# A change to a kernel

A Trainium2 kernel in Tile. Each change is traced through the code before it is run; then its result is given, and at the end why.

## The inputs

From the reference program:

~~~python
D_MODEL = 1024
BATCH = 1
SEQ = 256
DEPTH = 4
DEC_BATCH = 1
DEC_SEQ = 64
PAST_LEN = 256
CHUNK = 64
N_MIXERS = 3
N_RET = (DEPTH + 2) // 3
N_POOL = (DEPTH + 1) // 3
N_ATT = DEPTH // 3
D_FF = 2816
EPS = 1e-6
RET_HEADS = 4
RET_DK = D_MODEL // RET_HEADS
RET_DV = 2 * D_MODEL // RET_HEADS
ROPE_BASE = 10000.0
POOL_WINDOWS = (2, 4, 8, 16)
POOL_GROUPS = 4
POOL_GC = D_MODEL // POOL_GROUPS
POOL_BUF = 15
ATT_HEADS = 16
ATT_HD = D_MODEL // ATT_HEADS
LEFT_CHUNKS = 8
BAND_ROWS = LEFT_CHUNKS * CHUNK
REL_MIN = -(CHUNK - 1)
REL_MAX = 256
REL_SIZE = REL_MAX - REL_MIN + 1
NEG_INF = -1e30
kernel_name = 'hybrid_streaming_encoder_step'
F32 = jnp.float32
_drawn_inputs = setup_inputs
def setup_inputs(seed: int = 0) -> dict:
    key = jax.random.key(seed)
    ks = jax.random.split(key, 26)
    def nrm(k, shape, scale):
        return jax.random.normal(k, shape, F32) * scale
    wc = min(BAND_ROWS, PAST_LEN)
    d = D_MODEL
    return {
        'x_prompt': nrm(ks[0], (BATCH, SEQ, d), 1.0),
        'x_sample': nrm(ks[1], (DEC_BATCH, DEC_SEQ, d), 1.0),
        'c_prompt': nrm(ks[2], (BATCH, d), 1.0),
        'c_sample': nrm(ks[3], (DEC_BATCH, d), 1.0),
        'state_ret': nrm(ks[4], (N_RET, DEC_BATCH, RET_HEADS, RET_DK, RET_DV), 0.5),
        'state_pool': nrm(ks[5], (N_POOL, DEC_BATCH, POOL_BUF, d), 1.0),
        'cache_att_k': nrm(ks[6], (N_ATT, DEC_BATCH, wc, ATT_HEADS, ATT_HD), 1.0),
        'cache_att_v': nrm(ks[7], (N_ATT, DEC_BATCH, wc, ATT_HEADS, ATT_HD), 1.0),
        'norm_g': 1.0 + nrm(ks[8], (DEPTH, 3, d), 0.02),
        'ada_w': nrm(ks[9], (DEPTH, d, 9 * d), 0.5 * d ** -0.5),
        'ada_b': nrm(ks[10], (DEPTH, 9 * d), 0.02),
        'ffn1_w_in': nrm(ks[11], (DEPTH, d, 2 * D_FF), d ** -0.5),
        'ffn1_w_out': nrm(ks[12], (DEPTH, D_FF, d), D_FF ** -0.5),
        'ffn2_w_in': nrm(ks[13], (DEPTH, d, 2 * D_FF), d ** -0.5),
        'ffn2_w_out': nrm(ks[14], (DEPTH, D_FF, d), D_FF ** -0.5),
        'ret_w_in': nrm(ks[15], (N_RET, d, 6 * d), d ** -0.5),
        'ret_w_out': nrm(ks[16], (N_RET, 2 * d, d), (2 * d) ** -0.5),
        'ret_gn_g': 1.0 + nrm(ks[17], (N_RET, RET_HEADS, RET_DV), 0.02),
        'pool_w': nrm(ks[18], (N_POOL, POOL_GROUPS, POOL_GC, POOL_GC), POOL_GC ** -0.5),
        'pool_b': nrm(ks[19], (N_POOL, d), 0.02),
        'pool_scale': 1.0 + nrm(ks[20], (N_POOL, d), 0.02),
        'att_w_qkv': nrm(ks[21], (N_ATT, d, 3 * d), d ** -0.5),
        'att_w_o': nrm(ks[22], (N_ATT, d, d), d ** -0.5),
        'att_q_g': 1.0 + nrm(ks[23], (N_ATT, ATT_HD), 0.02),
        'att_k_g': 1.0 + nrm(ks[24], (N_ATT, ATT_HD), 0.02),
        'att_rel_bias': nrm(ks[25], (N_ATT, ATT_HEADS, REL_SIZE), 0.5),
    }
def setup_inputs(seed=0):
    import zlib
    import numpy as np
    out = dict(_drawn_inputs(seed))
    spreads = {}
    factors = {'cache_att_k': 2.8, 'ret_gn_g': 8.0, 'pool_b': 4.746, 'pool_scale': 8.0, 'att_q_g': 8.0}
    for name, (base, spread) in spreads.items():
        noise = np.random.default_rng([zlib.crc32(name.encode()), seed]).standard_normal(out[name].shape)
        drawn = base * np.exp(spread * noise) if base else spread * noise
        out[name] = __import__('jax').numpy.asarray(drawn.astype(out[name].dtype))
    for name, factor in factors.items():
        out[name] = (out[name] * factor).astype(out[name].dtype)
    return out
~~~

## The kernel

This version passes the check below. Parts that the changes do not touch are left out, as marked.

~~~python
import heapq
from collections import deque
from contextlib import ExitStack
import numpy as np
import concourse.bass as bass
import concourse.tile as tile
from concourse import mybir
from concourse._compat import with_exitstack
F32 = mybir.dt.float32
F32R = mybir.dt.float32r
I32 = mybir.dt.int32
AF = mybir.ActivationFunctionType
ALU = mybir.AluOpType
AX = mybir.AxisListType
PSUM = bass.MemoryType.PSUM
P = 128
D = 1024
KT = D // P
NP_, NS = 256, 64
NT = NP_ + NS
SEQS = ((0, NP_), (NP_, NT))
TOKT = ((0, 128), (128, 256), (256, 320))
NB = NT + 2
NPOOL = NB + 16
DEPTH = 4
DFF = 2816
FT = DFF // P
EPS = 1e-6
RH, RDK, RDV = 4, 256, 512
WINDOWS = (2, 4, 8, 16)
NBUF = 15
NPAIR = 8
HD = 64
REL_MIN, REL_MAX = -63, 256
NEG = -1e30
GAMMA = [1.0 - 2.0 ** (-5.0 - h) for h in range(RH)]
SUBS = []
for _i in range(DEPTH):
    SUBS += [("ffn1", _i), (("ret", "pool", "att")[_i % 3], _i), ("ffn2", _i)]
PE_STEP=1
ROOM_IN = {"ffn": 0.4, "ret": 0.1, "poo": 0.0, "att": 0.0}
# ... lines 42 to 47 stand in the diff
    out = []
    if kind in ("ffn1", "ffn2"):
        wi, wo = kind + "_w_in", kind + "_w_out"
        for m in range(FT):
            for kt in range(KT):
                out.append((wi, layer, kt, m * P))
                out.append((wi, layer, kt, DFF + m * P))
        for m in range(KT):
            for kt in range(FT):
                out.append((wo, layer, kt, m * P))
    elif kind == "ret":
        for h in range(RH):
            for base, n, w in ((0, 2, RDK), (D, 2, RDK), (2 * D, 4, RDV), (4 * D, 4, RDV)):
                for m in range(n):
                    for kt in range(KT):
                        out.append(("ret_w_in", j, kt, base + h * w + m * P))
        out += [("ret_w_out", j, kt, m * P) for m, kt in out_order(4 * RH, 12)]
    elif kind == "pool":
        for g in range(4):
            for kt in range(2):
                for m in range(2):
                    out.append(("pool_w", (j, g), kt, m * P))
    else:
        for hp, part in att_columns():
            for base in ((0, D), (2 * D,))[part]:
                for kt in range(KT):
                    out.append(("att_w_qkv", j, kt, base + hp * P))
        out += [("att_w_o", j, kt, m * P) for m, kt in out_order(NPAIR, 6)]
    return out
def out_order(nk, early):
    out = [(m, kt) for kts in (range(early), range(early, nk)) for m in range(4) for kt in kts]
    return out + [(m, kt) for m in range(4, KT) for kt in range(nk)]
def att_columns():
    late = (NPAIR - 3, NPAIR - 2, NPAIR - 1)
    out = []
    for hp in range(NPAIR):
        out += [(hp, 0)] if hp in late else [(hp, 0), (hp, 1)]
    return out + [(hp, 1) for hp in late]
def chunk_starts(subs):
    starts, n = [], 0
    for kind, layer in subs:
        starts.append(n)
        n += len(sub_tiles(kind, layer)) // 8
    return starts, n
def ada_plan(subs):
    starts, total = chunk_starts(subs)
    due, room = {}, [0.0] * total
    for n, (kind, layer) in enumerate(subs):
# ... lines 96 to 108 left out
    for v in order:
        if got[due[v] - 2] >= done + KT:
            for t in range(KT):
                done += 1
                c = max(1, int(np.searchsorted(got, done - 1e-6)) - 1)
                plan.setdefault(c, []).append(("d", v, t))
        else:
            on_pe.append(v)
    at = 1.0
    for i, v in enumerate(on_pe):
        rest = min((due[u] - 2 - at) / (KT / PE_STEP * (k + 1)) for k, u in enumerate(on_pe[i:]))
        for kt in range(0, KT, PE_STEP):
            plan.setdefault(int(at), []).append(("a", v, kt))
            at += max(0.0, rest)
    return plan
def ada_layout(subs):
    return {v: what for todo in ada_plan(subs).values() for what, v, _ in todo} | {0: "a", 1: "a"}
class Consts:
    def __init__(self):
        self.at, self.parts, self.n = {}, [], 0
    def add(self, name, a):
        a = np.asarray(a, np.float32).reshape(P, -1)
        self.at[name] = (self.n, self.n + a.shape[1])
        self.parts.append(a)
        self.n += a.shape[1]
def constants():
    c = Consts()
    c.add("ident", np.eye(P))
# ... lines 137 to 139 left out
    c.add("blk", blk)
    c.add("ones", np.ones((P, 1)))
    own = (np.arange(P) >= NP_ - NPOOL + P) & (np.arange(P) < NT - NPOOL + P)
    c.add("own", own)
    c.add("rest", ~own)
    return c
def tables():
    c = Consts()
    half = RDK // 2
    inv = np.float32(10000.0) ** (-np.arange(half, dtype=np.float32) / np.float32(half))
    ang = np.arange(NT, dtype=np.float32)[None, :] * inv.astype(np.float32)[:, None]
    c.add("cos", np.cos(ang.astype(np.float64)))
    c.add("sin", np.sin(ang.astype(np.float64)))
# ... lines 153 to 156 left out
    c.add("dec", dec)
    kd = np.stack([g[:, :, 0] ** (255 - np.arange(P)[:, None]), g[:, :, 0] ** (127 - np.arange(P)[:, None]),
                   g[:, :, 0] ** np.maximum(63 - np.arange(P)[:, None], 0)], axis=2) / 16.0
    c.add("kdec", kd)
    c.add("qdec", np.broadcast_to(g ** (np.arange(NS) + 1.0)[None, None, :], (P, RH, NS)))
    return c
def windows():
    out = np.zeros((P, 4, 448))
    for g, w in enumerate(WINDOWS):
# ... lines 166 to 170 left out
        for i in range(NS):
            c = 384 + i
            for p in range(i - w + 1, i + 1):
                row = first + NP_ + p if p >= 0 else first + NB + NBUF + p
# ... lines 175 to 177 left out
CONSTS, TABLES = constants(), tables()
class Stream:
    def __init__(self, k, subs):
        self.k, self.nc = k, k.nc
        self.plan = ada_plan(subs)
        _, self.total = chunk_starts(subs)
# ... lines 184 to 186 left out
        for n in range(self.total):
            todo = self.plan.get(n, [])
            if n + AHEAD < self.total:
                self.units.append(("m", n + AHEAD))
# ... lines 191 to 196 left out
        for _ in range(NRAW):
            self.load()
    def load(self):
# ... lines 200 to 203 left out
        t = self.k.raw.tile([P, 1024], F32, tag="raw", name="raw")
        src = self.k.wmain[u[1]] if u[0] == "m" else self.k.wada[u[1], u[2]]
        self.nc.sync.dma_start(out=t, in_=src)
        self.loaded.append((u, t))
# ... lines 208 to 211 left out
    def split_hi(self, c):
        if c < self.total:
            t = self.take(("m", c))
            hi = self.k.split.tile([P, 1024], F32R, tag="hi", name="hi")
            self.nc.scalar.activation(out=hi, in_=t, func=AF.Copy)
            self.split_t[c] = [hi, t]
    def split_lo(self, c):
        if c < self.total:
            hi, t = self.split_t[c]
            lo = self.k.split.tile([P, 1024], F32R, tag="lo", name="lo")
            self.nc.vector.tensor_tensor(out=lo, in0=t, in1=hi.bitcast(F32), op=ALU.subtract)
            self.load()
            self.split_t[c][1] = lo
    def next_tile(self):
        return self.next_tiles(1)
    def next_tiles(self, n):
# ... lines 228 to 242 left out
        hi, lo = self.split_t[self.chunk]
        s = slice(self.pos * P, (self.pos + n) * P)
        self.pos += n
        return hi[:, s], lo[:, s]
class Kernel:
    def __init__(self, ctx, tc, a, subs):
        self.tc, self.nc, self.a = tc, tc.nc, a
        self.subs = subs
# ... lines 251 to 264 stand in the diff
            t = one.tile(shape, F32, tag=name, name=name)
            self.nc.sync.dma_start(out=t, in_=a[name])
            return t
        nc = self.nc
        self.ct = load("ct", [P, KT, 2])
        self.x = load("xt", [P, KT, NT])
# ... lines 271 to 275 left out
        def load_late():
            tab = load("tab", [P, TABLES.n])
            self.vecs = load("vecs", [P, 52])
            def const(name, *dims):
                lo, hi = TABLES.at[name]
                ap = tab[:, lo:hi]
# ... lines 282 to 284 left out
            self.qdec = const("qdec", RH, NS)
# ... lines 286 to 288 left out
        self.xh = one.tile([P, KT, NPOOL], F32R, tag="xh", name="xh")
        self.xl = one.tile([P, KT, NPOOL], F32R, tag="xl", name="xl")
        self.rx = one.tile([P, NPOOL], F32, tag="rx", name="rx")
        self.acc = one.tile([P, 384], F32, tag="acc", name="acc")
        self.cpad = one.tile([P, KT, 32], F32, tag="cpad", name="cpad")
        nc.vector.memset(self.rx, 1.0)
        nc.vector.memset(self.acc, 0.0)
        nc.vector.memset(self.cpad, 0.0)
        self.modv = {}
        self.ada_ps = None
    def mm3(self, out, hi, lo, xh, xl, start, stop):
        t = self.nc.tensor
# ... lines 301 to 319 stand in the diff
        v = self.nc.vector
        y = self.small.tile([P, n], F32, tag=f"y{n}", name="y")
        hm = self.small.tile([P, n], F32, tag=f"hm{n}", name="hm")
        t = self.small.tile([P, n], F32, tag=f"nt{n}", name="nt")
        v.tensor_scalar(out=y.bitcast(I32), in0=m.bitcast(I32), scalar1=-0.5, scalar2=1597463007.0,
                        op0=ALU.mult, op1=ALU.add)
        v.tensor_scalar(out=hm, in0=m, scalar1=-0.5, scalar2=None, op0=ALU.mult)
        for _ in range(3):
            v.tensor_tensor(out=t, in0=y, in1=hm, op=ALU.mult)
            v.tensor_tensor(out=t, in0=t, in1=y, op=ALU.mult)
            v.scalar_tensor_tensor(out=y, in0=t, scalar=1.5, in1=y, op0=ALU.add, op1=ALU.mult)
        return y
    def at(self, delay, f):
        self.queued += 1
        heapq.heappush(self.queue, (self.now + delay, self.queued, f))
    def after_norm(self, delay, f):
        self.at(max(delay, self.rx_at - self.now), f)
# ... lines 337 to 343 left out
    def ada_pe(self, v, kts):
        nc = self.nc
        for kt in kts:
# ... lines 347 to 353 left out
        if kts[-1] == KT - 1:
            tr = self.small.tile([P, KT, 32], F32, tag="adat", name="adat", bufs=1)
# ... lines 356 to 358 left out
    def ada_dve(self, v, i):
# ... lines 360 to 363 left out
        for s in range(2):
            nc.vector.scalar_tensor_tensor(out=self.junk, in0=t, scalar=1.0, in1=self.cb[:, s], op0=ALU.mult,
                                           op1=ALU.mult, accum_out=self.modv[v][:, i, s:s + 1])
# ... lines 367 to 369 left out
    def ada_end(self, v, o, src):
# ... lines 371 to 373 left out
        tt.tensor_tensor(out=o, in0=src, in1=self.ada_b[:, v].to_broadcast(dims), op=ALU.add)
        kind = self.subs[n][0]
        if what == 1:
            tt.scalar_tensor_tensor(out=o, in0=o, scalar=1.0, in1=self.norm_g[:, n].to_broadcast(dims),
                                    op0=ALU.add, op1=ALU.mult)
        elif what == 2 and kind in ("ffn1", "ffn2"):
            tt.tensor_scalar(out=o, in0=o, scalar1=0.5, scalar2=None, op0=ALU.mult)
        self.modv[v] = o
    def operand_hi(self, n, t):
        g = self.modv[3 * n + 1]
        for s, (b, e) in enumerate(SEQS):
            self.nc.scalar.activation(out=self.xh[:, t, b:e], in_=self.x[:, t, b:e], func=AF.Copy,
                                      scale=g[:, t, s:s + 1])
    def operand_lo(self, n, t):
        g = self.modv[3 * n + 1]
        for s, (b, e) in enumerate(SEQS):
            self.nc.vector.scalar_tensor_tensor(
# ... lines 391 to 397 stand in the diff
        if t:
            self.nc.vector.tensor_tensor(out=self.acc[:, 0:NT], in0=self.acc[:, 0:NT], in1=sq[:, 0:NT], op=ALU.add)
    def shift_columns(self, n):
        nc = self.nc
        b = self.modv[3 * n]
        nc.scalar.activation(out=self.xh[:, :, NT:NB], in_=b, func=AF.Copy)
        nc.vector.tensor_tensor(out=self.xl[:, :, NT:NB], in0=b, in1=self.xh[:, :, NT:NB].bitcast(F32), op=ALU.subtract)
    def rstd(self, cols):
        ps = self.wk.tile([P, 512], F32, tag="wk", name="stat")
        for k, (b, e) in enumerate(cols):
            self.nc.tensor.matmul(out=ps[:, k:k + 1], lhsT=self.acc[:, b:e], rhs=self.ones, start=True, stop=True)
        m = self.small.tile([P, 3], F32, tag="m3", name="m3")
        self.nc.vector.tensor_scalar(out=m, in0=ps[:, 0:3], scalar1=1.0 / D, scalar2=EPS, op0=ALU.mult, op1=ALU.add)
        return self.rsqrt(m, 3)
    def begin(self):
        nc = self.nc
        st = {}
        def stat():
            st["y"] = self.rstd(tuple((P * k, P * k + P) for k in range(3)))
        def spread():
            y = st["y"]
            ps = self.wk.tile([P, 512], F32, tag="wk", name="rps")
            for k, (b, e) in enumerate(TOKT):
                nc.tensor.matmul(out=ps[:, b:e], lhsT=y[:, k:k + 1].to_broadcast([P, P]), rhs=self.ident[:, 0:e - b],
                                 start=True, stop=True)
            nc.vector.tensor_copy(out=self.rx[:, 0:NT], in_=ps[:, 0:NT])
        self.at(5, stat)
        self.at(8, spread)
        self.rx_at = self.now + 8
    def residual(self, n, m, ps, gain=None):
        nc = self.nc
        self.finish_operand()
        g = self.modv[3 * n + 2] if gain is None else gain
        for s, (b, e) in enumerate(SEQS):
            nc.vector.scalar_tensor_tensor(out=self.x[:, m, b:e], in0=ps[:, b:e], scalar=g[:, m, s:s + 1],
                                           in1=self.x[:, m, b:e], op0=ALU.mult, op1=ALU.add)
        self.after_residual(n, m)
    def after_residual(self, n, m):
# ... lines 436 to 439 left out
        sq = self.square(m)
        def rest():
            self.operand_lo(n + 1, m)
            self.add_square(m, sq)
        self.unfinished = rest
        if m == KT - 1:
            self.finish_operand()
        else:
            self.at(1, self.finish_operand)
    def finish_operand(self):
        f, self.unfinished = self.unfinished, None
        if f is not None:
            f()
    def project(self, ps, ncol=NB):
# ... lines 454 to 491 stand in the diff
                    if n + 1 < len(self.subs):
                        self.shift_columns(n + 1)
# ... lines 494 to 500 stand in the diff
        with self.tc.tile_pool(name=f"ret{n}", bufs=2) as rp:
            y1 = [None] * (4 * RH)
            self.begin()
            for h in range(RH):
                self.retention_head(rp, j, h, y1)
            self.out_projection(n, 4 * RH, 12, y1)
    def retention_head(self, rp, j, h, y1):
        nc, a = self.nc, self.a
        q, k, v, g, o, on = [], [], [], [], [], []
# ... lines 510 to 526 stand in the diff
            v_(out=r0, in0=r0, in1=r1, op=ALU.subtract)
            v_(out=z0, in0=z0, in1=self.sin, op=ALU.mult)
            v_(out=z1, in0=z1, in1=self.cos, op=ALU.mult)
            v_(out=r1, in0=z0, in1=z1, op=ALU.add)
            z[:] = [r0, r1]
        def halves(t):
            return ((0, P, 0),) if t < 2 else ((0, NS, 0), (0, NS, NS))
        def k_rows(ts):
            ps = wk()
            for i, t in enumerate(ts):
# ... lines 537 to 540 left out
            for i, t in enumerate(ts):
                for b, e, o in halves(t):
                    nc.scalar.activation(out=kd[o:o + e, t, :], in_=ps[b:e, 256 * i:256 * i + 256], func=AF.Copy,
                                         scale=self.kdec[b:e, h, t:t + 1])
        def v_rows(t):
            b, e = TOKT[t]
            ps = wk()
            for i in range(4):
                nc.tensor.transpose(out=ps[0:e - b, P * i:P * i + P], in_=v[i][:, b:e], identity=self.ident)
            for b, e, o in halves(t):
                nc.scalar.activation(out=vt[o:o + e, t, :], in_=ps[b:e, :], func=AF.Copy)
        def scores():
            ps = wk()
            for out, kb, ke, qb, qe in ((ps[:, 0:256], 0, 128, 0, 256), (ps[:, 256:384], 128, 256, 128, 256),
                                        (ps[0:NS, 384:448], 256, 320, 256, 320)):
                for d in range(2):
                    nc.tensor.matmul(out=out, lhsT=k[d][:, kb:ke], rhs=q[d][:, qb:qe], start=d == 0, stop=d == 1)
            nc.vector.tensor_tensor(out=sd[:, 0:256], in0=ps[:, 0:256], in1=self.dec[:, h, :], op=ALU.mult)
            nc.vector.tensor_tensor(out=sd[:, 256:384], in0=ps[:, 256:384], in1=self.dec[:, h, 0:128], op=ALU.mult)
            nc.vector.tensor_tensor(out=sd[0:NS, 384:448], in0=ps[0:NS, 384:448], in1=self.dec[0:NS, h, 0:NS],
                                    op=ALU.mult)
            for d in range(2):
                nc.vector.tensor_tensor(out=qd[:, d], in0=q[d][:, NP_:NT], in1=self.qdec[:, h, :], op=ALU.mult)
        def attend(t):
# ... lines 565 to 567 left out
            ps = wk()
            pairs = (((sd[:, 0:128], vt[:, 0]),), ((sd[:, 128:256], vt[:, 0]), (sd[:, 256:384], vt[:, 1])),
                     ((qd[:, 0], s0[:, 0]), (qd[:, 1], s0[:, 1]), (sd[0:NS, 384:448], vt[0:NS, 2])))[t]
            for i, (w, x) in enumerate(pairs):
                nc.tensor.matmul(out=ps[0:r, :], lhsT=w, rhs=x, start=i == 0, stop=i == len(pairs) - 1)
            o.append(ps)
            st = self.small.tile([P, 6], F32, tag="bn", name="bn")
            nc.vector.bn_stats(out=st[0:r], in_=ps[0:r, :])
            nc.vector.bn_aggr(out=mv[0:r, t, :], in_=st[0:r])
        def group_norm():
            m = self.small.tile([P, 3], F32, tag="gnm", name="gnm")
            nc.vector.tensor_scalar(out=m, in0=mv[:, :, 1], scalar1=EPS, scalar2=None, op0=ALU.add)
            y = self.rsqrt(m, 3)
            nb = self.small.tile([P, 3], F32, tag="gnb", name="gnb")
            nc.vector.scalar_tensor_tensor(out=nb, in0=mv[:, :, 0], scalar=-1.0, in1=y, op0=ALU.mult, op1=ALU.mult)
            for t, (b, e) in enumerate(TOKT):
                r = e - b
                u = rp.tile([P, RDV], F32, tag="on", name="on", bufs=3)
                nc.scalar.activation(out=u[0:r], in_=o[t][0:r, :], func=AF.Identity, scale=y[0:r, t:t + 1],
                                     bias=nb[0:r, t:t + 1])
                on.append(u)
        def gate(i):
            ps = wk()
            for t, (b, e) in enumerate(TOKT):
# ... lines 592 to 598 stand in the diff
        def state_prompt(d):
# ... lines 600 to 606 stand in the diff
            ps = [wk(), wk()]
            for d in range(2):
# ... lines 609 to 621 stand in the diff
            nonlocal s0
            s0 = rp.tile([P, 2, RDV], F32, tag="s0", name="s0", bufs=1)
# ... lines 624 to 637 stand in the diff
        self.at(9, group_norm)
        last = h == RH - 1
        for i in range(4):
            self.at(13 + (1 if last else 2) * i, lambda i=i: gate(i))
# ... lines 642 to 649 stand in the diff
            hi, lo = self.stream.next_tile()
            if i == 0 and n + 1 < len(self.subs):
                self.shift_columns(n + 1)
# ... lines 653 to 661 stand in the diff
        nc, a = self.nc, self.a
        v = nc.vector
        cols = ((0, P), (P, 2 * P), (NPOOL - P, NPOOL))
        with self.tc.tile_pool(name=f"pool{n}", bufs=1) as pp:
            def one(name, shape):
                return pp.tile(shape, F32, tag=name, name=name)
            g, b = self.modv[3 * n + 1], self.modv[3 * n]
# ... lines 669 to 672 left out
            nc.scalar.activation(out=self.xh[:, :, NB:NPOOL], in_=buf, func=AF.Copy)
            v.tensor_tensor(out=self.xl[:, :, NB:NPOOL], in0=buf, in1=self.xh[:, :, NB:NPOOL].bitcast(F32),
                            op=ALU.subtract)
            gain, add = one("gain", [P, KT, 2]), one("add", [P, KT, 2])
            rows = one("rows", [P, KT, 2, NBUF])
            for s, (_, e) in enumerate(SEQS):
                v.tensor_tensor(out=gain[:, :, s], in0=self.modv[3 * n + 2][:, :, s], in1=self.vecs[:, 40:48],
                                op=ALU.mult)
                v.tensor_tensor(out=add[:, :, s], in0=gain[:, :, s], in1=self.vecs[:, 32:40], op=ALU.mult)
                nc.scalar.activation(out=rows[:, :, s], in_=self.x[:, :, e - NBUF:e], func=AF.Copy)
            u = [one(f"u{t}", [P, D]) for t in range(3)]
# ... lines 684 to 691 stand in the diff
                        c = 4 * q + 2 * i + kt
                        for t, (c0, c1) in enumerate(cols):
                            self.mm3(ps[t, q][:, 256 * i:256 * i + 256], self.xh[:, c, c0:c1], self.xl[:, c, c0:c1],
                                     hi, lo, kt == 0, kt == 1)
                if q == 0:
                    y = self.rstd(cols)
                    v.tensor_tensor(out=y[:, 2:3], in0=y[:, 2:3], in1=self.own, op=ALU.mult)
                    v.tensor_tensor(out=y[:, 2:3], in0=y[:, 2:3], in1=self.rest, op=ALU.add)
                    for m in range(KT):
                        for s, (c0, c1) in enumerate(SEQS):
                            nc.gpsimd.tensor_scalar(out=self.x[:, m, c0:c1], in0=self.x[:, m, c0:c1],
                                                    scalar1=add[:, m, s:s + 1], scalar2=None, op0=ALU.add)
            if n + 1 < len(self.subs):
                self.shift_columns(n + 1)
            for t in range(3):
                nc.scalar.activation(out=u[t][:, 0:512], in_=ps[t, 0], func=AF.Copy, scale=y[:, t:t + 1])
# ... lines 708 to 714 stand in the diff
                self.residual(n, m, po, gain)
            rp = self.wk.tile([P, 512], F32, tag="wk", name="rps")
            for t, (c0, c1) in enumerate(TOKT):
                o = c0 - cols[t][0]
                nc.tensor.matmul(out=rp[:, c0:c1], lhsT=y[:, t:t + 1].to_broadcast([P, P]),
                                 rhs=self.ident[:, o:o + c1 - c0], start=True, stop=True)
            full = [P, KT, NBUF]
            for s, (_, e) in enumerate(SEQS):
                r = rows[:, :, s]
                v.tensor_tensor(out=r, in0=r, in1=rp[:, None, e - NBUF:e].to_broadcast(full), op=ALU.mult)
                v.tensor_tensor(out=r, in0=r, in1=g[:, :, s:s + 1].to_broadcast(full), op=ALU.mult)
                v.tensor_tensor(out=r, in0=r, in1=b[:, :, s:s + 1].to_broadcast(full), op=ALU.add)
            nc.gpsimd.dma_start(out=a["pool_o"], in_=rows)
    def attention(self, n, layer):
        nc, a = self.nc, self.a
        with self.tc.tile_pool(name=f"att{n}", bufs=2) as ap:
            o1 = [None] * NPAIR
            self.begin()
            pairs = [self.attention_pair(ap, hp, o1) for hp in range(NPAIR)]
            for hp, part in att_columns():
                pairs[hp][part]()
            self.out_projection(n, NPAIR, 6, o1)
    def attention_pair(self, ap, hp, o1):
        nc, a = self.nc, self.a
        ts = nc.vector.tensor_scalar
        fb, fs, ck, cv, vt, pr, pt = (None,) * 7
        z = {}
        def start():
            nonlocal fb, fs, ck, cv, vt, pr, pt
            fb = ap.tile([P, 2, 384], F32, tag="fb", name="fb")
            nc.gpsimd.dma_start(out=fb, in_=a["fb"][:, hp])
            nc.gpsimd.memset(fb[0:64, :, 320:384], NEG)
            fs = ap.tile([P, NT], F32, tag="fs", name="fs")
# ... lines 748 to 769 stand in the diff
                for t, (b, e) in enumerate(TOKT):
                    c = 6 * i + 2 * t
                    for o in ((0,) if e - b == P else (0, 64)):
                        nc.tensor.matmul(out=ps[o:o + e - b, c:c + 2], lhsT=z[s][:, b:e], rhs=self.blk,
                                         start=True, stop=True)
            m = self.small.tile([P, 12], F32, tag="m12", name="m12")
            ts(out=m, in0=ps[:, 0:12], scalar1=1.0 / HD, scalar2=EPS, op0=ALU.mult, op1=ALU.add)
            y = z["y"] = self.rsqrt(m, 12)
            rq = z["rq"] = self.small.tile([P, 6], F32, tag="rq", name="rq")
            ts(out=rq, in0=y[:, 0:6], scalar1=HD ** -0.5, scalar2=None, op0=ALU.mult)
        def v_rows():
            ps = wk()
            for t, (b, e) in enumerate(TOKT):
                nc.tensor.transpose(out=ps[0:e - b, P * t:P * t + P], in_=z["v"][:, b:e], identity=self.ident)
            nc.scalar.activation(out=vt[:, 0:2].rearrange("p a b -> p (a b)"), in_=ps[:, 0:256], func=AF.Copy)
            nc.scalar.activation(out=vt[0:NS, 2], in_=ps[0:NS, 256:384], func=AF.Copy)
        def keys():
            ps = wk()
            for t, (b, e) in enumerate(TOKT):
                r = e - b
                w = z["y"][0:r, 6 + 2 * t:8 + 2 * t]
# ... lines 791 to 797 stand in the diff
            nc.gpsimd.dma_start(out=a["k_o"][hp], in_=kn)
            z["kq"] = kq
            ts(out=ck, in0=ck, scalar1=self.vecs[:, 48:49], scalar2=None, op0=ALU.mult)
        def softmax(parts):
            n = len(parts)
            nm = self.small.tile([P, n], F32, tag=f"nm{n}", name="nm")
            sm = self.small.tile([P, n], F32, tag=f"sm{n}", name="sm")
            for i, p in enumerate(parts):
                nc.vector.tensor_reduce(out=nm[:, i:i + 1], in_=p, axis=AX.X, op=ALU.max, negate=True)
                nc.scalar.activation(out=p, in_=p, func=AF.Exp, bias=nm[:, i:i + 1], accum_out=sm[:, i:i + 1])
            nc.vector.reciprocal(out=sm, in_=sm)
            for i, p in enumerate(parts):
                ts(out=p, in0=p, scalar1=sm[:, i:i + 1], scalar2=None, op0=ALU.mult)
        def scored(out, ps, rq, bias):
            nc.vector.scalar_tensor_tensor(out=out, in0=ps, scalar=rq, in1=bias, op0=ALU.mult, op1=ALU.add)
        def prompt_scores():
            q, k = z["q"], z["kq"]
            parts = []
            for e in range(2):
                ps = wk()
# ... lines 818 to 820 left out
                for t, (b, f) in enumerate(((0, 128), (128, 384))):
                    p = pr[:, 384 * e + b:384 * e + f]
                    scored(p, ps[:, b:f], z["rq"][:, 2 * t + e:2 * t + e + 1], fb[:, e, 384 - (f - b):384])
                    parts.append(p)
            softmax(parts)
        def sample_scores():
            ps = wk()
            q, k = z["q"], z["kq"]
# ... lines 829 to 832 left out
            p = pr[:, 768:1088]
# ... lines 834 to 837 left out
        def turn(e):
            ps = wk()
            src = [pr[:, c:min(c + P, 1088)] for c in range(384 * e, min(384 * e + 384, 1088), P)]
            for i, p in enumerate(src):
                r = p.shape[1]
                nc.tensor.transpose(out=ps[0:r, P * i:P * i + P], in_=p, identity=self.ident)
            if e < 2:
                nc.scalar.activation(out=pt[e], in_=ps[:, 0:384], func=AF.Copy)
            else:
                nc.scalar.activation(out=pt[e][:, 0:256], in_=ps[:, 0:256], func=AF.Copy)
                nc.scalar.activation(out=pt[e][0:NS, 256:384], in_=ps[0:NS, 256:384], func=AF.Copy)
        def values():
            ps = wk()
            for e in range(2):
                r = slice(64 * e, 64 * e + 64)
                s = pt[2].rearrange("p (t x) -> p t x", t=3)[:, :, 64 * e:64 * e + 64]
                for out, pairs in ((ps[r, 0:128], ((vt[:, 0, r], pt[e][:, 0:128]),)),
                                   (ps[r, 128:256], ((vt[:, 0, r], pt[e][:, 128:256]), (vt[:, 1, r], pt[e][:, 256:384]))),
                                   (ps[r, 256:320], ((cv[:, 0, r], s[:, 0]), (cv[:, 1, r], s[:, 1]),
                                                     (vt[0:NS, 2, r], s[0:NS, 2])))):
# ... lines 858 to 876 stand in the diff
    k = Kernel(ctx, tc, a, subs)
    nc = k.nc
    k.stream = Stream(k, subs)
    nc.scalar.activation(out=k.cpad[:, :, 0:2], in_=k.ct, func=AF.Silu)
    for t in range(KT):
        k.add_square(t, k.square(t))
# ... lines 883 to 896 left out
    nc.scalar.activation(out=k.cb, in_=k.cb, func=AF.Silu)
    for n, (kind, layer) in enumerate(subs):
# ... lines 899 to 907 left out
def kernel_body(ctx, tc, a, subs=SUBS):
    with tc.manual_schedule():
        build(ctx, tc, a, subs)
def feature_major(v, n):
    return np.ascontiguousarray(np.asarray(v).reshape(n, KT, P).transpose(2, 0, 1))
def lay_out(inputs, subs=SUBS):
    i = {k: np.asarray(v) for k, v in inputs.items()}
    f = np.float32
    tiles = [t for kind, layer in subs for t in sub_tiles(kind, layer)]
    wmain = np.empty((len(tiles) // 8, P, 8, P), f)
    for n, (w, j, kt, col) in enumerate(tiles):
# ... lines 919 to 934 left out
    fs = fb[0:NS, :, 0:NT].reshape(NS, NPAIR, 2, NT)
# ... lines 936 to 942 left out
    return {
# ... lines 944 to 952 left out
        "s0": i["state_ret"][:, 0].reshape(2, RH, 2, P, RDV).transpose(0, 1, 3, 2, 4),
        "win": windows(),
        "buf": np.concatenate([i["state_pool"][0, 0], np.zeros((1, D), f)]).reshape(16, KT, P).transpose(2, 1, 0),
        "ckt": i["cache_att_k"][0, 0].reshape(NP_, NPAIR, P).transpose(2, 1, 0),
        "cv": i["cache_att_v"][0, 0].reshape(2, P, D).transpose(1, 0, 2),
        "fb": fb.reshape(P, NPAIR, 2, 384),
        "fs": fs.transpose(2, 0, 1, 3).reshape(P, NPAIR, NT),
    }
OUTS = {
    "yt": (P, KT, NT),
    "ret_p": (2, RH, 2, P, RDV),
    "ret_s": (2, RH, 2, P, RDV),
    "pool_o": (P, KT, 2, NBUF),
    "k_o": (NPAIR, P, NT),
    "v_o": (NPAIR, P, NT),
}
def kernel(**inputs):
# ... lines 970 to 973 left out
    for name, v in lay_out(inputs).items():
        v = np.ascontiguousarray(v, dtype=np.float32)
        arrays[f"in_{name}"] = v
        a[name] = nc.dram_tensor(f"in_{name}", v.shape, F32, kind="ExternalInput").ap()
    for name, shape in OUTS.items():
        a[name] = nc.dram_tensor(f"out_{name}", shape, F32, kind="ExternalOutput").ap()
# ... lines 980 to 985 left out
    vo = got["v_o"].transpose(2, 0, 1).reshape(NT, 16, HD)
    pool = got["pool_o"].transpose(2, 3, 1, 0).reshape(2, NBUF, D)
    c = np.ascontiguousarray
    return (c(y[None, :NP_]), c(y[None, NP_:]),
            got["ret_p"].reshape(2, 1, RH, RDK, RDV), got["ret_s"].reshape(2, 1, RH, RDK, RDV),
            c(pool[None, 0:1]), c(pool[None, 1:2]),
            c(ko[None, None, :NP_]), c(vo[None, None, :NP_]), c(ko[None, None, NP_:]), c(vo[None, None, NP_:]))
~~~

## The check

Each version is built for the chip and then run in the instruction-level simulator with its race detector on. The run must end, and the outputs must be finite and agree with the reference within bounds. A version can fail by a data race, a semaphore race, a deadlock, NaN or inf, wrong values, a read of memory that it has not written, or a refusal by the build. The simulator fills memory that was never written with NaN and refuses most reads of bytes that still belong to an earlier tile. Tile gives a tile its slot at its first write; tiles of one tag take their slots in the order in which the code first writes them, while other ready work may be reordered; a deadlock over slots is found when the kernel is built. The race detector takes semaphore waits and drains, with what follows from them, as order. Queue order serves between TensorE's matmuls and transposes, except in the row-tile case below; on another engine it does not order a compute instruction's write after an earlier compute instruction's read, whatever the distance. It also counts as data races, when nothing orders them, two engines on one PSUM bank and 32-partition quadrant, reads included; two matmuls from different row tiles of one tiling mode into one bank and quadrant; and two Pool instructions in which different Q7 cores both read or both write the same 16 partitions, the cores being counted from each operand's start partition. A wait on an engine's compute instruction covers its earlier compute instructions. Most reads of SBUF or PSUM bytes last written under another tensor's name are refused, padding included.

## Change 1, to the kernel above

~~~diff
--- before.py
+++ after.py
@@ -42,6 +42,7 @@
 ROOM_OUT = {"ffn": 0.6, "ret": 0.4, "poo": 0.0, "att": 0.3}
 AHEAD = 3
 NRAW = 6
+NTWIN, NWIDE = 24, 2
 NSPLIT = AHEAD + 1
 def sub_tiles(kind, layer):
     j = layer // 3
@@ -251,14 +252,15 @@
         self.wmain, self.wada = a["wmain"], a["wada"]
         self.now, self.queued, self.queue = 0, 0, []
         self.rx_at = 0
-        self.unfinished = None
+        self.unfinished, self.half = None, None
         one = self.one = ctx.enter_context(tc.tile_pool(name="one", bufs=1))
         self.raw = ctx.enter_context(tc.tile_pool(name="raw", bufs=NRAW))
         self.split = ctx.enter_context(tc.tile_pool(name="split", bufs=NSPLIT))
         self.mod = ctx.enter_context(tc.tile_pool(name="mod", bufs=4))
         self.small = ctx.enter_context(tc.tile_pool(name="small", bufs=2))
-        self.wide = ctx.enter_context(tc.tile_pool(name="wide", bufs=48))
-        self.mm = ctx.enter_context(tc.tile_pool(name="mm", bufs=4, space=PSUM))
+        self.twin = ctx.enter_context(tc.tile_pool(name="twin", bufs=NTWIN))
+        self.wide = ctx.enter_context(tc.tile_pool(name="wide", bufs=NWIDE))
+        self.mm = ctx.enter_context(tc.tile_pool(name="mm", bufs=2, space=PSUM))
         self.wk = ctx.enter_context(tc.tile_pool(name="wk", bufs=3, space=PSUM))
         self.adap = ctx.enter_context(tc.tile_pool(name="adap", bufs=1, space=PSUM))
         def load(name, shape):
@@ -301,19 +303,32 @@
         t.matmul(out=out, lhsT=hi, rhs=xh, start=start, stop=False)
         t.matmul(out=out, lhsT=hi, rhs=xl, start=False, stop=False)
         t.matmul(out=out, lhsT=lo, rhs=xh, start=False, stop=stop)
-    def wide_t(self, name, dt=F32):
-        return self.wide.tile([P, NB], dt, tag="w", name=name)
+    def banks(self):
+        self.half = None
+        return self.mm.tile([P, 2, 512], F32, tag="mm", name="mm")
+    def bank(self):
+        if self.half is None:
+            t = self.banks()
+            self.half = t[:, 1]
+            return t[:, 0]
+        t, self.half = self.half, None
+        return t
+    def twins(self, name, dt=F32, n=2):
+        return self.twin.tile([P, n, NB], dt, tag="twin", name=name)
+    def single(self, name):
+        return self.wide.tile([P, NT], F32, tag="wide", name=name)
     def parts(self, src):
-        hi, lo = self.wide_t("ph", F32R), self.wide_t("pl", F32R)
-        self.nc.scalar.activation(out=hi[:, 0:NT], in_=src, func=AF.Copy)
-        self.nc.vector.tensor_tensor(out=lo[:, 0:NT], in0=src, in1=hi[:, 0:NT].bitcast(F32), op=ALU.subtract)
+        t = self.twins("part", F32R)
+        hi, lo = t[:, 0, 0:NT], t[:, 1, 0:NT]
+        self.nc.scalar.activation(out=hi, in_=src, func=AF.Copy)
+        self.nc.vector.tensor_tensor(out=lo, in0=src, in1=hi.bitcast(F32), op=ALU.subtract)
         return hi, lo
     def parts_later(self, src, done):
-        hi = self.wide_t("ph", F32R)
-        self.nc.scalar.activation(out=hi[:, 0:NT], in_=src, func=AF.Copy)
+        t = self.twins("part", F32R)
+        hi, lo = t[:, 0, 0:NT], t[:, 1, 0:NT]
+        self.nc.scalar.activation(out=hi, in_=src, func=AF.Copy)
         def rest():
-            lo = self.wide_t("pl", F32R)
-            self.nc.vector.tensor_tensor(out=lo[:, 0:NT], in0=src, in1=hi[:, 0:NT].bitcast(F32), op=ALU.subtract)
+            self.nc.vector.tensor_tensor(out=lo, in0=src, in1=hi.bitcast(F32), op=ALU.subtract)
             done((hi, lo))
         self.at(1, rest)
     def rsqrt(self, m, n):
@@ -391,7 +406,7 @@
                 out=self.xl[:, t, b:e], in0=self.x[:, t, b:e], scalar=g[:, t, s:s + 1],
                 in1=self.xh[:, t, b:e].bitcast(F32), op0=ALU.mult, op1=ALU.subtract)
     def square(self, t):
-        sq = self.acc if t == 0 else self.wide_t("sq")
+        sq = self.acc if t == 0 else self.single("sq")
         self.nc.scalar.activation(out=sq[:, 0:NT], in_=self.x[:, t, :], func=AF.Square)
         return sq
     def add_square(self, t, sq):
@@ -454,38 +469,37 @@
         for kt in range(KT):
             hi, lo = self.stream.next_tile()
             self.mm3(ps[:, 0:ncol], hi, lo, self.xh[:, kt, 0:ncol], self.xl[:, kt, 0:ncol], kt == 0, kt == KT - 1)
-    def normed(self, ps, name):
-        t = self.wide_t(name)
-        self.nc.vector.tensor_tensor(out=t, in0=ps[:, 0:NB], in1=self.rx[:, 0:NB], op=ALU.mult)
+    def normed(self, ps):
+        n = ps.shape[1]
+        t = self.twins("twin", n=n)
+        self.nc.vector.tensor_tensor(out=t, in0=ps[:, :, 0:NB],
+                                     in1=self.rx[:, None, 0:NB].to_broadcast([P, n, NB]), op=ALU.mult)
+        return [t[:, i] for i in range(n)]
+    def shifted(self, t, func=AF.Identity):
+        for s, (b, e) in enumerate(SEQS):
+            self.nc.scalar.activation(out=t[:, b:e], in_=t[:, b:e], func=func, bias=t[:, NT + s:NT + s + 1])
         return t
-    def shifted(self, t, func=AF.Identity, out=None):
-        out = t if out is None else out
-        for s, (b, e) in enumerate(SEQS):
-            self.nc.scalar.activation(out=out[:, b:e], in_=t[:, b:e], func=func, bias=t[:, NT + s:NT + s + 1])
-        return out
     def ffn(self, n):
         nc = self.nc
         hid = []
-        def evac(pg, pu):
-            tg, tu = self.normed(pg, "tg"), self.normed(pu, "tu")
-            self.shifted(tg, AF.Silu)
-            self.at(1, lambda: combine(tg, tu))
-        def combine(tg, tu):
-            for s, (b, e) in enumerate(SEQS):
-                nc.vector.scalar_tensor_tensor(out=tu[:, b:e], in0=tu[:, b:e], scalar=tu[:, NT + s:NT + s + 1],
-                                               in1=tg[:, b:e], op0=ALU.add, op1=ALU.mult)
-            self.parts_later(tu[:, 0:NT], hid.append)
+        def evac(ps):
+            g, u = self.normed(ps)
+            self.shifted(g, AF.Silu)
+            self.shifted(u)
+            self.at(1, lambda: combine(g[:, 0:NT], u[:, 0:NT]))
+        def combine(g, u):
+            nc.vector.tensor_tensor(out=u, in0=u, in1=g, op=ALU.mult)
+            self.parts_later(u, hid.append)
         self.begin()
         for m in range(FT):
-            pg = self.mm.tile([P, 512], F32, tag="mm", name="pg")
-            pu = self.mm.tile([P, 512], F32, tag="mm", name="pu")
+            ps = self.banks()
             for kt in range(KT):
-                for ps in (pg, pu):
+                for i in range(2):
                     hi, lo = self.stream.next_tile()
-                    self.mm3(ps[:, 0:NB], hi, lo, self.xh[:, kt, 0:NB], self.xl[:, kt, 0:NB], kt == 0, kt == KT - 1)
-            self.after_norm(1, lambda pg=pg, pu=pu: evac(pg, pu))
+                    self.mm3(ps[:, i, 0:NB], hi, lo, self.xh[:, kt, 0:NB], self.xl[:, kt, 0:NB], kt == 0, kt == KT - 1)
+            self.after_norm(1, lambda ps=ps: evac(ps))
         for m in range(KT):
-            po = self.mm.tile([P, 512], F32, tag="mm", name="po")
+            po = self.bank()
             for kt in range(FT):
                 hi, lo = self.stream.next_tile()
                 if m == 0 and kt == 0:
@@ -494,7 +508,7 @@
                 if kt >= len(hid):
                     self.flush()
                 h, l = hid[kt]
-                self.mm3(po[:, 0:NT], hi, lo, h[:, 0:NT], l[:, 0:NT], kt == 0, kt == FT - 1)
+                self.mm3(po[:, 0:NT], hi, lo, h, l, kt == 0, kt == FT - 1)
             self.residual(n, m, po)
     def retention(self, n, layer):
         nc, a, j = self.nc, self.a, layer // 3
@@ -510,17 +524,18 @@
         vt = rp.tile([P, 3, RDV], F32, tag="vt", name="vt", bufs=1)
         kd = rp.tile([P, 3, RDK], F32, tag="kd", name="kd", bufs=1)
         sd = rp.tile([P, 448], F32, tag="sd", name="sd", bufs=1)
-        qd = rp.tile([P, 2, NS], F32, tag="qd", name="qd")
+        qd = rp.tile([P, 2, NS], F32, tag="qd", name="qd", bufs=1)
         mv = self.small.tile([P, 3, 2], F32, tag="mv", name="mv")
         def wk():
             return self.wk.tile([P, 512], F32, tag="wk", name="wk")
         def linear(ps, dst):
-            dst.append(self.shifted(self.normed(ps, "lin")))
+            dst += [self.shifted(t) for t in self.normed(ps)]
         def gated(ps):
-            g.append(self.shifted(self.normed(ps, "gate"), AF.Silu))
+            g.extend(self.shifted(t, AF.Silu) for t in self.normed(ps))
         def rotate(z):
             z0, z1 = (t[:, 0:NT] for t in z)
-            r0, r1 = self.wide_t("r0")[:, 0:NT], self.wide_t("r1")[:, 0:NT]
+            r = self.twins("rot")
+            r0, r1 = r[:, 0, 0:NT], r[:, 1, 0:NT]
             v_ = nc.vector.tensor_tensor
             v_(out=r0, in0=z0, in1=self.cos, op=ALU.mult)
             v_(out=r1, in0=z1, in1=self.sin, op=ALU.mult)
@@ -592,7 +607,7 @@
                 nc.tensor.transpose(out=ps[:, b:e], in_=on[t][0:e - b, P * i:P * i + P],
                                     identity=self.ident[0:e - b, 0:e - b])
             c = 16 * j + 4 * h + i
-            y = self.wide_t("y")[:, 0:NT]
+            y = self.single("y")
             nc.vector.scalar_tensor_tensor(out=y, in0=ps[:, 0:NT], scalar=self.vecs[:, c:c + 1], in1=g[i][:, 0:NT],
                                            op0=ALU.mult, op1=ALU.mult)
             y1[4 * h + i] = self.parts(y)
@@ -600,7 +615,7 @@
             ps = wk()
             for t in range(2):
                 nc.tensor.matmul(out=ps, lhsT=kd[:, t, P * d:P * d + P], rhs=vt[:, t], start=t == 0, stop=t == 1)
-            st = rp.tile([P, RDV], F32, tag="st", name="st", bufs=4)
+            st = rp.tile([P, RDV], F32, tag="st", name="st", bufs=3)
             nc.scalar.activation(out=st, in_=ps, func=AF.Copy)
             nc.gpsimd.dma_start(out=a["ret_p"][j, h, d], in_=st)
         def state_sample():
@@ -609,13 +624,14 @@
                 r = slice(NS * d, NS * d + NS)
                 nc.tensor.matmul(out=ps[d], lhsT=kd[r, 2, P * d:P * d + P], rhs=vt[r, 2], start=True, stop=True)
             for d in range(2):
-                st = rp.tile([P, RDV], F32, tag="st", name="st", bufs=4)
+                st = rp.tile([P, RDV], F32, tag="st", name="st", bufs=3)
                 nc.vector.scalar_tensor_tensor(out=st, in0=s0[:, d], scalar=float(GAMMA[h] ** 64), in1=ps[d],
                                                op0=ALU.mult, op1=ALU.add)
                 nc.gpsimd.dma_start(out=a["ret_s"][j, h, d], in_=st)
-        def column(f):
-            ps = self.mm.tile([P, 512], F32, tag="mm", name="pr")
-            self.project(ps)
+        def columns(f):
+            ps = self.banks()
+            for i in range(2):
+                self.project(ps[:, i])
             self.after_norm(1, lambda: f(ps))
         s0 = None
         def load_state():
@@ -624,14 +640,13 @@
             nc.gpsimd.dma_start(out=s0, in_=a["s0"][j, h])
         self.at(12, load_state)
         for z in (q, k):
-            for _ in range(2):
-                column(lambda ps, z=z: linear(ps, z))
+            columns(lambda ps, z=z: linear(ps, z))
             self.after_norm(1, lambda z=z: rotate(z))
         self.at(7, lambda: k_rows((0, 1)))
         self.at(8, scores)
         self.at(9, lambda: k_rows((2,)))
-        for _ in range(4):
-            column(lambda ps: linear(ps, v))
+        for _ in range(2):
+            columns(lambda ps: linear(ps, v))
         for t in range(3):
             self.at(4 + t, lambda t=t: v_rows(t))
             self.at(7 + t, lambda t=t: attend(t))
@@ -642,8 +657,8 @@
         for d in range(2):
             self.at(18 + d if last else 14 + 2 * d, lambda d=d: state_prompt(d))
         self.at(20, state_sample)
-        for _ in range(4):
-            column(gated)
+        for _ in range(2):
+            columns(gated)
     def out_projection(self, n, nk, early, operands):
         ps = {}
         for i, (m, kt) in enumerate(out_order(nk, early)):
@@ -653,9 +668,9 @@
             if operands[kt] is None:
                 self.flush()
             if kt == 0:
-                ps[m] = self.mm.tile([P, 512], F32, tag="mm", name="po")
+                ps[m] = self.bank()
             h, l = operands[kt]
-            self.mm3(ps[m][:, 0:NT], hi, lo, h[:, 0:NT], l[:, 0:NT], kt == 0, kt == nk - 1)
+            self.mm3(ps[m][:, 0:NT], hi, lo, h, l, kt == 0, kt == nk - 1)
             if kt == nk - 1:
                 self.residual(n, m, ps[m])
     def pooling(self, n, layer):
@@ -684,8 +699,7 @@
             ps = {}
             for q in range(2):
                 for t in range(3):
-                    pool, tag = (self.wk, "wk") if q == 1 and t else (self.mm, "mm")
-                    ps[t, q] = pool.tile([P, 512], F32, tag=tag, name="pm")
+                    ps[t, q] = (self.wk.tile([P, 512], F32, tag="wk", name="pm") if q == 1 and t else self.bank())
                 for i in range(2):
                     for kt in range(2):
                         hi, lo = self.stream.next_tiles(2)
@@ -708,7 +722,7 @@
             for t in range(3):
                 v.tensor_scalar(out=u[t][:, 512:D], in0=ps[t, 1], scalar1=y[:, t:t + 1], scalar2=None, op0=ALU.mult)
             for m in range(KT):
-                po = self.mm.tile([P, 512], F32, tag="mm", name="po")
+                po = self.bank()
                 for t, (w0, w1, b0, b1) in enumerate(((0, 256, 0, 256), (256, 384, 128, 256), (384, 448, 256, 320))):
                     nc.tensor.matmul(out=po[:, b0:b1], lhsT=u[t][:, P * m:P * m + P], rhs=win[:, m // 2, w0:w1],
                                      start=t != 1, stop=t != 0)
@@ -748,22 +762,22 @@
             nc.gpsimd.dma_start(out=fs, in_=a["fs"][:, hp])
             ck = ap.tile([P, NP_], F32, tag="ck", name="ck")
             nc.gpsimd.dma_start(out=ck, in_=a["ckt"][:, hp])
-            cv = ap.tile([P, 2, P], F32, tag="cv", name="cv", bufs=3)
+            cv = ap.tile([P, 2, P], F32, tag="cv", name="cv")
             nc.gpsimd.dma_start(out=cv, in_=a["cv"][:, :, P * hp:P * hp + P])
             vt = ap.tile([P, 3, P], F32, tag="vt", name="vt")
             pr = ap.tile([P, 1088], F32, tag="pr", name="pr")
             pt = [ap.tile([P, 384], F32, tag=f"pt{e}", name="pt", bufs=1) for e in range(3)]
         def wk():
             return self.wk.tile([P, 512], F32, tag="wk", name="wk")
-        def linear(ps, name):
-            t = self.shifted(self.normed(ps, name))
-            z[name] = t[:, 0:NT]
-            if name == "v":
-                nc.gpsimd.dma_start(out=a["v_o"][hp], in_=t[:, 0:NT])
-            else:
-                sq = self.wide_t("sq")
-                nc.scalar.activation(out=sq[:, 0:NT], in_=t[:, 0:NT], func=AF.Square)
-                z[name + "2"] = sq
+        def linear(ps, names):
+            sq = self.twins("sq") if names == "qk" else None
+            for i, (t, name) in enumerate(zip(self.normed(ps), names)):
+                z[name] = self.shifted(t)[:, 0:NT]
+                if name == "v":
+                    nc.gpsimd.dma_start(out=a["v_o"][hp], in_=z[name])
+                else:
+                    z[name + "2"] = sq[:, i]
+                    nc.scalar.activation(out=z[name + "2"][:, 0:NT], in_=z[name], func=AF.Square)
         def stats():
             ps = wk()
             for i, s in enumerate(("q2", "k2")):
@@ -791,7 +805,8 @@
                 for i in range(2):
                     nc.tensor.matmul(out=ps[64 * i:64 * i + 64, b:e], lhsT=w[:, i:i + 1].to_broadcast([r, 64]),
                                      rhs=self.ident[0:r, 0:r], start=True, stop=True)
-            kn, kq = self.wide_t("kn")[:, 0:NT], self.wide_t("kq")[:, 0:NT]
+            t = self.twins("keys")
+            kn, kq = t[:, 0, 0:NT], t[:, 1, 0:NT]
             nc.vector.scalar_tensor_tensor(out=kn, in0=z["k"], scalar=self.vecs[:, 49:50], in1=ps[:, 0:NT],
                                            op0=ALU.mult, op1=ALU.mult)
             ts(out=kq, in0=kn, scalar1=self.vecs[:, 48:49], scalar2=None, op0=ALU.mult)
@@ -858,19 +873,19 @@
                     for i, (w, x) in enumerate(pairs):
                         nc.tensor.matmul(out=out, lhsT=w, rhs=x, start=i == 0, stop=i == len(pairs) - 1)
             o1[hp] = self.parts(ps[:, 0:NT])
-        def column(name):
-            ps = self.mm.tile([P, 512], F32, tag="mm", name="pr")
-            self.project(ps)
-            self.after_norm(1, lambda: linear(ps, name))
+        def columns(names):
+            ps = self.banks()[:, 0:len(names)]
+            for i in range(len(names)):
+                self.project(ps[:, i])
+            self.after_norm(1, lambda: linear(ps, names))
         def first():
             start()
-            column("q")
-            column("k")
+            columns("qk")
             for delay, f in ((4, stats), (7, keys), (9, prompt_scores), (10, sample_scores), (13, lambda: turn(0)),
                              (14, lambda: turn(1)), (15, lambda: turn(2)), (17, values)):
                 self.at(delay, f)
         def second():
-            column("v")
+            columns("v")
             self.at(5, v_rows)
         return first, second
 def build(ctx, tc, a, subs=SUBS):
~~~

### Trace

1. The diff, in order.
- Constants: `NTWIN, NWIDE = 24, 2`.
- `Kernel.__init__`: `half` is added. Pool `wide` falls from 48 slots to 2, pool `twin` with 24 slots is new, and PSUM pool `mm` goes from `bufs=4` to `bufs=2`.
- Helpers: `banks()` takes a `[P, 2, 512]` mm tile, `bank()` hands out its halves, and `twins` and `single` replace `wide_t`. `parts` and `parts_later` use one twin.
- `square` uses `single`. `normed` evacuates 1 or 2 banks in one VectorE op.
- - `ffn`: one mm tile per m in the input loop, a `bank()` half per m in the output loop, `shifted(u)` on ScalarE, then a multiply.
- `retention_head`: `qd` to 1 buffer, `st` to 3, `columns` projects two columns per mm tile, `rotate` uses a twin.
- `out_projection` and `pooling` use `bank()`.
- `attention_pair`: `cv` from 3 buffers to 2, `columns("qk")`, `columns("v")`, twins for `sq` and the keys.

2. Does PSUM fit? An mm tile is 2 x 512 x 4 = 4096 bytes, two banks. 2 x 2 + 3 (wk) + 1 (adap) = 8 banks, all that the Trainium skill's PSUM page gives. Each matmul into an mm tile stays inside one bank, the widest being `ps[:, i, 0:NB]` with 322 columns. This fits.

3. SBUF: formerly 48 x 322 x 4 = 61824 bytes. Now 24 x 644 x 4 = 61824 plus 2 x 1280 = 2560. Against that, `qd` gives back 512, `st` 2048 and `cv` 1024 in their own phases. Growth is small, and the whole total cannot be formed from the printed lines.

4. Are the new operands legal? `normed` reads one PSUM input and one SBUF input broadcast by step 0, partitions from dim 0. `shifted` takes a [P,1] bias from columns 320 and 321 of the same twin, which `normed` has written (NB = 322). For `ps[:, :, 0:NB]` with n = 1, `banks()[:, 0:1]` keeps three dims. `sq[:, i]` is written in columns 0:320 and read only through `z[s][:, b:e]`, at most 320. These close.

5. Is the ffn arithmetic kept? Before: (u + shift) * silu(g). Now `shifted(u)` adds the shift with Identity and `combine` multiplies. Same value; float32 operands, then `parts_later` splits as before.

6. `parts_later` allocates the twin first and writes `lo` one tick later. Both halves are one tile, released only after the matmuls that read it. ffn needs 22 part twins at the end, plus one g/u twin still live: 23 of 24. It fits, as 44 + 2 of 48 did.

7. `square` with `wide` at 2 slots: `add_square` follows at most one tick later or at the next residual, since `finish_operand` runs at the head of `residual`. At most one is outstanding. In `build`, each square is followed at once by its add. Closed.

8. Now mm slots. `normed` reads `self.rx`, written by `spread`, which `begin` queues with `self.at(8, spread)` and `self.rx_at = self.now + 8`. `after_norm` puts every evacuation at or after `rx_at`. How many weight tiles make a tick? The lines that advance `now` are left out, but printed unchanged code bounds it. For pair 5, `values` is queued 17 ticks after its first part ends (tile 5 x 24 + 16 = 136). `v_rows`, which writes `vt`, is queued 5 ticks after its second part ends (tile 120 + 48 + 8 = 176). `values` reads `vt`, so 176 tiles + 5 ticks may not come after 136 tiles + 17 ticks: 40 tiles fit in 12 ticks, so a tick is at least 3.33 tiles, 4 if whole. `rx_at` is therefore about 32 tiles after `begin`, 28 if the count lags by one tick.

9. ffn under that figure: m = 0 uses tiles 0-15 (slot A), m = 1 tiles 16-31 (slot B), m = 2 first writes A at tile 32, where `next_tile` precedes the matmul. `spread` and evac 0 are issued by then. Slot B is wanted at tile 48, its evac one tick after 32. Closed.

10. retention: q uses A for tiles 0-15, k uses B for 16-31, and the first v pair wants A at tile 32, evacuated at `rx_at`. Closed, with the same margin.

11. attention: `att_columns()` begins (0,0), (0,1), (1,0). `columns("qk")` of pair 0 takes A for tiles 0-15. `columns("v")` calls `self.banks()[:, 0:len(names)]`: one column, yet a whole two-bank tile, B, for tiles 16-23. Pair 1's `columns("qk")` makes the third mm tile and first writes it at tile 24, needing A. A's reader is `linear` of pair 0, queued at `rx_at`, tile 28 at the earliest. Before the change q, k and v held three banks, pair 1's q took the fourth at tile 24, and only its k at tile 32 reused a bank. So the old order just fitted.

12. Can the wait at tile 24 be met otherwise? A is released after `normed` reads it; `normed` needs `rx`; `rx` needs the `spread` matmuls on TensorE, issued after pair 1's matmuls at tiles 24 and on. The Trainium skill's TensorE page says matmuls stay in program order, only LDWEIGHTS being pulled ahead. `with tc.manual_schedule()` marks the code's order as the one kept, so `spread` would not be moved ahead. The `flush()` call stands in `ffn` and `out_projection`, not on this path. TensorE waits for slot A, A waits for `linear`, `linear` for `rx`, `rx` for TensorE: a cycle.

13. Remaining places. `out_projection`: four open groups are two mm tiles; the last gated tile is evacuated a tick after it ends, and the second `bank()` tile starts 24 or more tiles later. `pooling`: `bank()` gives four halves of two tiles, read into `u` before `po`. `cv` with two buffers holds the Pool queue until `values` of pair hp-2; nothing `values` needs is behind it.

14. Weighing: operands, space and arithmetic close. The slot cycle in the attention sub-layer holds on any run in written order and would be met when the build places slots. What could undo it is a scheduler that moves `spread` ahead despite the manual schedule. The forecast is a deadlock.

Verdict before the run: it deadlocks (chance of passing: 8 in 100).

### Result

The version deadlocked.

~~~text
DeadlockException: Deadlock detected!
Tile mm_16138 (needed by I-16147, InstMatmult from kernel.py::303) is waiting for a slot of tag 'mm' (without tag= or offset=, a tile's tag is its name) of pool 'mm' (bufs=2); all of that tag's slots are held by mm_16012, mm_16073.
Tile raw_16207 (needed by I-16208, InstDMACopy from kernel.py::207) is waiting for a slot of tag 'raw' (without tag= or offset=, a tile's tag is its name) of pool 'raw' (bufs=6); all of that tag's slots are held by raw_15910, raw_15972, raw_16029, raw_16059, raw_16110, raw_16145.
If the tiles on a line above must be live at the same time, raise bufs= for their tag or give some of them another tag.
  line 995, in kernel: with tile.TileContext(nc) as tc:
~~~

## Trying a fix

Steps 11 and 12 found this fault. `mm_16138` is pair 1's "qk" tile, stopped at its first matmul I-16147; `mm_16012` and `mm_16073` are pair 0's "qk" and "v" tiles. The `raw_16207` line follows from that stop. The "v" column must leave `mm`; a `bank()` half would still occupy that slot.

~~~diff
--- before.py
+++ after.py
@@ -875,5 +875,5 @@
             o1[hp] = self.parts(ps[:, 0:NT])
         def columns(names):
-            ps = self.banks()[:, 0:len(names)]
+            ps = (self.banks() if names == "qk" else self.wk.tile([P, 1, 512], F32, tag="wk", name="pv"))
             for i in range(len(names)):
                 self.project(ps[:, i])
~~~

Pair 1 now takes the free `mm` slot at tile 24; the next "qk" comes at tile 48, after `rx_at`. In `wk`, v, the statistics tile and `rps` need at most three slots. Later at most two "v" tiles overlap, leaving one for the helpers, whose printed uses are read out at once. PSUM stays at eight banks. Risks are a left-out helper that holds two `wk` tiles, the Pool queue waiting on `cv`, and the uncounted SBUF total. Chance of passing: 83 in 100.

The patched version passed the check.

The run confirms that the order now has no slot cycle; it was not run on a chip. The patch cures the fault for the check. It gives up one of three `wk` slots while a "v" column waits. "must leave `mm`" is too strong: `att_columns` also sets when the third slot is wanted. The forecast's ticks rest on left-out lines.

## Why change 1 failed

A slot is taken at the tile's first write, in code order, so where `manual_schedule` keeps the written order and that first write is a matmul, no later matmul may be what frees the slot; the rule comes from the check's description and from that kept order. Before the change, one-bank tiles in four slots protected these lines: pair 1's q at tile 24 found a free bank, and the first reuse fell at tile 32, once `spread` was written.

On a chip. The build stops while the instructions are being ordered, so no program exists and nothing reaches a chip.

The trace in hindsight. The forecast was right. Steps 11 and 12 decided it.

One step is wrong for attention, though its conclusion stands. Step 13 says of `out_projection` that "the second `bank()` tile starts 24 or more tiles later". That is retention's figure, 2 x 12; attention calls it with 6, so there the second tile starts after 12.

Step 8 inferred the tick from printed delays, since the lines that advance `now` are left out. Its bound, 40 tiles in 12 ticks, recounts correctly, but it is only a lower bound, so it does not by itself give the "about 32 tiles" on which steps 9 and 10 rest. The other side comes from the kernel before the change, which passed: its ffn reused a bank at tile 32, so `spread` and the first evacuation had to be issued by then. Step 12 took `manual_schedule` to keep the written order, and the result bears that out.

The build stopped in attention, so the claims on operands and `cv` were not run to the end in the failing version. The patched version keeps those lines, `cv` with two buffers included, and passed. The trace named no second fault, and the run of the patched version showed none.

To carry over. When PSUM tiles are merged so that fewer slots each hold more columns, count in weight tiles when each slot is first wanted again, including a column that fills only half a slot. Compare that with when the matmuls its evacuation depends on are issued on the same TensorE queue.
